# Two of the four weight sums in each paired-block product scheme move from VectorE to accumulating DMAs on the GpSimd queue, with new product, chunk and Pool ordering

A Trainium2 kernel in raw Bass, reviewed for correctness before it was run.

## The reference

~~~python
import math
import jax, jax.numpy as jnp
from jax import lax
import numpy as np
D_MODEL = 2048
BATCH = 1
SEQ = 256
DEPTH = 2
HEAD_DIM = 128
ATTN_HEADS = 12
ATTN_WIDTH = ATTN_HEADS * HEAD_DIM
DILATION_PATTERNS = ((128, 1), (512, 4), (2048, 16))
ATTN_BLOCK = 128
CONV_WIDTH = 1536
CONV_KERNEL = 3
RET_HEADS = 12
RET_HEAD_DIM = 128
RET_WIDTH = RET_HEADS * RET_HEAD_DIM
RET_CHUNK = 128
ROPE_BASE = 10000.0
NORM_EPS = 1e-6
IN_WIDTHS = (ATTN_WIDTH, ATTN_WIDTH, ATTN_WIDTH, ATTN_WIDTH,
             CONV_WIDTH, CONV_WIDTH, CONV_WIDTH, CONV_WIDTH,
             RET_WIDTH, RET_WIDTH, RET_WIDTH, RET_WIDTH,
             D_MODEL, D_MODEL, D_MODEL)
N_IN = sum(IN_WIDTHS)
kernel_name = "hybrid_dilated_conv_retention_gated_merge"
def rms_norm(x, g):
    xf = x.astype(jnp.float32)
    y = xf * lax.rsqrt(jnp.mean(xf * xf, axis=-1, keepdims=True) + NORM_EPS)
    return (y * g.astype(jnp.float32)).astype(x.dtype)
def dilated_pattern_attn(q, k, v, window, dil):
    B, S, H, E = q.shape
    n = S // dil
    w = window // dil
    blk = math.gcd(n, ATTN_BLOCK)
    nblk = n // blk
    qs = q.reshape(B, nblk, blk, dil, H, E)
    pad = ((0, 0), (w, 0), (0, 0), (0, 0), (0, 0))
    kp = jnp.pad(k.reshape(B, n, dil, H, E), pad)
    vp = jnp.pad(v.reshape(B, n, dil, H, E), pad)
    kidx = (jnp.arange(nblk) * blk)[:, None] + jnp.arange(blk + w)[None, :]
    kb = kp[:, kidx]
    vb = vp[:, kidx]
    qpos = (jnp.arange(nblk) * blk)[:, None] + jnp.arange(blk)[None, :]
    kpos = kidx - w
    dist = qpos[:, :, None] - kpos[:, None, :]
    mask = (kpos[:, None, :] >= 0) & (dist >= 0) & (dist <= w)
    s = jnp.einsum('bnqrhe,bnkrhe->bnrhqk', qs, kb) * (E ** -0.5)
    s = jnp.where(mask[None, :, None, None], s, -jnp.inf)
    m = jnp.max(s, axis=-1)
    p = jnp.exp(s - m[..., None])
    l = jnp.sum(p, axis=-1)
    o = jnp.einsum('bnrhqk,bnkrhe->bnqrhe', p, vb)
    m_t = m.transpose(0, 1, 4, 2, 3)
    l_t = l.transpose(0, 1, 4, 2, 3)
    o = (o / l_t[..., None]).reshape(B, S, H, E)
    lse = (m_t + jnp.log(l_t)).reshape(B, S, H)
    return o, lse
def dilated_mixture_attn(q, k, v):
    q = q.astype(jnp.float32); k = k.astype(jnp.float32); v = v.astype(jnp.float32)
    outs, lses = [], []
    for window, dil in DILATION_PATTERNS:
        o, lse = dilated_pattern_attn(q, k, v, window, dil)
        outs.append(o); lses.append(lse)
    alpha = jax.nn.softmax(jnp.stack(lses, 0), axis=0)
    return jnp.einsum('gbsh,gbshe->bshe', alpha, jnp.stack(outs, 0))
def causal_short_conv(u, w, b):
    K = w.shape[0]
    S = u.shape[1]
    up = jnp.pad(u, ((0, 0), (K - 1, 0), (0, 0)))
    y = b + w[K - 1] * u
    for j in range(K - 1):
        y = y + w[j] * up[:, j:j + S]
    return y
def rotary(x, pos):
    half = x.shape[-1] // 2
    inv_freq = ROPE_BASE ** (-jnp.arange(half, dtype=jnp.float32) / half)
    ang = pos[:, None] * inv_freq[None, :]
    cos = jnp.cos(ang)[None, :, None, :]
    sin = jnp.sin(ang)[None, :, None, :]
    x1, x2 = x[..., :half], x[..., half:]
    return jnp.concatenate([x1 * cos - x2 * sin, x1 * sin + x2 * cos], axis=-1)
def retention(q, k, v):
    B, S, H, E = q.shape
    C = RET_CHUNK
    nc = S // C
    pos = jnp.arange(S, dtype=jnp.float32)
    q = rotary(q.astype(jnp.float32), pos)
    k = rotary(k.astype(jnp.float32), pos) * (E ** -0.5)
    v = v.astype(jnp.float32)
    log_gamma = jnp.log1p(-jnp.exp2(-5.0 - jnp.arange(H, dtype=jnp.float32)))
    idx = jnp.arange(C, dtype=jnp.float32)
    rel = idx[:, None] - idx[None, :]
    decay_mask = jnp.where(rel[None] >= 0,
                           jnp.exp(jnp.maximum(rel, 0.0)[None] * log_gamma[:, None, None]), 0.0)
    q_decay = jnp.exp((idx + 1.0)[None, :] * log_gamma[:, None])[None, :, :, None]
    k_decay = jnp.exp((C - 1.0 - idx)[None, :] * log_gamma[:, None])[None, :, :, None]
    chunk_decay = jnp.exp(C * log_gamma)[None, :, None, None]
    def chunks(t):
        return t.reshape(B, nc, C, H, E).transpose(1, 0, 3, 2, 4)
    def step(state, inp):
        qi, ki, vi = inp
        inner = jnp.einsum('bhqe,bhke->bhqk', qi, ki) * decay_mask[None]
        o = jnp.einsum('bhqk,bhke->bhqe', inner, vi) \
            + jnp.einsum('bhqe,bhef->bhqf', qi, state) * q_decay
        state = state * chunk_decay + jnp.einsum('bhke,bhkf->bhef', ki * k_decay, vi)
        return state, o
    state0 = jnp.zeros((B, H, E, E), jnp.float32)
    _, o = lax.scan(step, state0, (chunks(q), chunks(k), chunks(v)))
    o = o.transpose(1, 0, 3, 2, 4).reshape(B, S, H, E)
    return o * lax.rsqrt(jnp.mean(o * o, axis=-1, keepdims=True) + NORM_EPS)
def hybrid_layer(x, pre_g, post_g, w_in, conv_w, conv_b, w_branch_a, w_branch_c, w_branch_r, w_out):
    B, S, _ = x.shape
    h = rms_norm(x, pre_g)
    proj = h @ w_in
    cuts, acc = [], 0
    for wdt in IN_WIDTHS[:-1]:
        acc += wdt
        cuts.append(acc)
    (q_a, k_a, v_a, z_a, u_c, b_c, c_c, z_c,
     q_r, k_r, v_r, z_r, g_a, g_c, g_r) = jnp.split(proj, cuts, axis=-1)
    ah = lambda t: t.reshape(B, S, ATTN_HEADS, HEAD_DIM)
    o_a = dilated_mixture_attn(ah(q_a), ah(k_a), ah(v_a)).reshape(B, S, ATTN_WIDTH).astype(x.dtype)
    o_a = o_a * jax.nn.silu(z_a)
    o_c = b_c * causal_short_conv(c_c * u_c, conv_w, conv_b) * jax.nn.silu(z_c)
    rh = lambda t: t.reshape(B, S, RET_HEADS, RET_HEAD_DIM)
    o_r = retention(rh(q_r), rh(k_r), rh(v_r)).reshape(B, S, RET_WIDTH).astype(x.dtype)
    o_r = o_r * jax.nn.silu(z_r)
    merged = (jax.nn.sigmoid(g_a) * (o_a @ w_branch_a)
              + jax.nn.sigmoid(g_c) * (o_c @ w_branch_c)
              + jax.nn.sigmoid(g_r) * (o_r @ w_branch_r))
    y = merged @ w_out
    return x + rms_norm(y, post_g)
def setup_inputs(seed: int = 0) -> dict:
    key = jax.random.key(seed)
    ks = jax.random.split(key, 11)
    f32 = jnp.float32
    x = jax.random.normal(ks[0], (BATCH, SEQ, D_MODEL), f32)
    pre_norm_g = 1.0 + 0.1 * jax.random.normal(ks[1], (DEPTH, D_MODEL), f32)
    post_norm_g = 1.0 + 0.1 * jax.random.normal(ks[2], (DEPTH, D_MODEL), f32)
    w_in = jax.random.normal(ks[3], (DEPTH, D_MODEL, N_IN), f32) * (D_MODEL ** -0.5)
    conv_w = jax.random.normal(ks[4], (DEPTH, CONV_KERNEL, CONV_WIDTH), f32) * (CONV_KERNEL ** -0.5)
    conv_b = 0.02 * jax.random.normal(ks[5], (DEPTH, CONV_WIDTH), f32)
    w_branch_a = jax.random.normal(ks[6], (DEPTH, ATTN_WIDTH, D_MODEL), f32) * (ATTN_WIDTH ** -0.5)
    w_branch_c = jax.random.normal(ks[7], (DEPTH, CONV_WIDTH, D_MODEL), f32) * (CONV_WIDTH ** -0.5)
    w_branch_r = jax.random.normal(ks[8], (DEPTH, RET_WIDTH, D_MODEL), f32) * (RET_WIDTH ** -0.5)
    w_out = jax.random.normal(ks[9], (DEPTH, D_MODEL, D_MODEL), f32) * (D_MODEL ** -0.5)
    return {"x": x, "pre_norm_g": pre_norm_g, "post_norm_g": post_norm_g, "w_in": w_in,
            "conv_w": conv_w, "conv_b": conv_b, "w_branch_a": w_branch_a,
            "w_branch_c": w_branch_c, "w_branch_r": w_branch_r, "w_out": w_out}
def reference(x, pre_norm_g, post_norm_g, w_in, conv_w, conv_b, w_branch_a, w_branch_c, w_branch_r, w_out):
    for layer in range(DEPTH):
        x = hybrid_layer(x, pre_norm_g[layer], post_norm_g[layer], w_in[layer],
                         conv_w[layer], conv_b[layer], w_branch_a[layer],
                         w_branch_c[layer], w_branch_r[layer], w_out[layer])
    return x
_drawn_inputs = setup_inputs
def setup_inputs(seed=0):
    import zlib
    import numpy as np
    out = dict(_drawn_inputs(seed))
    spreads = {}
    factors = {'conv_b': 3.398}
    for name, (base, spread) in spreads.items():
        noise = np.random.default_rng([zlib.crc32(name.encode()), seed]).standard_normal(out[name].shape)
        drawn = base * np.exp(spread * noise) if base else spread * noise
        out[name] = __import__('jax').numpy.asarray(drawn.astype(out[name].dtype))
    for name, factor in factors.items():
        out[name] = (out[name] * factor).astype(out[name].dtype)
    return out
~~~

## The kernel before

This version passed the check below.

Parts that the change does not touch are left out, as marked.

~~~python
import math
from contextlib import ExitStack
import numpy as np
import concourse.bass as bass
from concourse import mybir
F32 = mybir.dt.float32
F32R = mybir.dt.float32r
ALU = mybir.AluOpType
ACT = mybir.ActivationFunctionType
AX_X = mybir.AxisListType.X
P = 128
DEPTH = 2
D_MODEL = 2048
SEQ = 256
TILES = SEQ // P
WIDTH = 1536
HEADS = WIDTH // P
DILATIONS = ((128, 1), (512, 4), (2048, 16))
ROPE_BASE = 10000.0
EPS = 1e-6
COLS = 512
HPB = COLS // P
GROUPS = WIDTH // COLS
OUT_BLOCKS = D_MODEL // COLS
KT = D_MODEL // P
KT_MIX = WIDTH // P
CHUNK = 4
HALF = 2
RAW_SLOTS = 5
SPLIT_SLOTS = 4
SIDE_BANKS = 4
MIXERS = ("attention", "conv", "retention")
SECTION = {"attention": {"q": 0, "k": 1, "v": 2, "z": 3},
           "conv": {"u": 4, "b": 5, "c": 6, "z": 7},
           "retention": {"q": 8, "k": 9, "v": 10, "z": 11}}
ROLES = {"attention": "vqkz", "conv": "bzuc", "retention": "vqkz"}
GATES_AT = 12 * GROUPS
X_STEPS = TILES * KT // HPB
MERGE_TURNED = 2
PLAIN_TAIL = tuple(("gate", j) for j in range(OUT_BLOCKS)) + tuple(("branch", j) for j in range(OUT_BLOCKS))
TAIL = {"attention": PLAIN_TAIL, "conv": PLAIN_TAIL, "retention": PLAIN_TAIL}
PAIRED_GATES = {"attention": (2,), "conv": (2,), "retention": (2,)}
CONST_PARTS = (("ident", P), ("log_count", 3 * P), ("causal", 3 * P), ("cos", TILES * 64),
               ("sin", TILES * 64), ("neg_sin", TILES * 64), ("gamma_q", TILES * HEADS),
               ("gamma_v", TILES * HEADS))
CONST_AT, CONST_COLS = {}, 0
# ... lines 47 to 49 left out
PARAM_COLS = KT + 4 * KT_MIX
# ... lines 51 to 62 left out
    for j in range(OUT_BLOCKS):
        blocks.append(("w_out", COLS * j, KT, ("out", "", "", j)))
    return blocks
BLOCKS = layer_blocks()
NBLOCKS = len(BLOCKS)
PER_BLOCK_GROUP = len(ROLES["attention"])
MIXER_BLOCKS = PER_BLOCK_GROUP * GROUPS + 2 * OUT_BLOCKS
BLOCK_NO = {b[3]: n for n, b in enumerate(BLOCKS)}
def gate_block(mixer, j):
    return BLOCK_NO["gate", mixer, "", j]
def branch_block(mixer, j):
    return BLOCK_NO["branch", mixer, "", j]
def first_block(mixer, g):
    return MIXER_BLOCKS * MIXERS.index(mixer) + PER_BLOCK_GROUP * g
PAIRS = sorted([gate_block(m, j) for m in MIXERS for j in PAIRED_GATES[m]]
               + [first_block("conv", g) + 2 for g in range(GROUPS)])
GATE_PAIRS = [n for n in PAIRS if BLOCKS[n][3][0] == "gate"]
PAIR_OF = {n + i: n for n in PAIRS for i in range(2)}
PRODUCTS = {"p1": ((0, 0), None), "q5": ((0, 0), (1, 0)), "p6": ((0, 0), (1, 1)), "p7": ((1, 0), (1, 1)),
            "q3": ((1, 1), None), "p2": ((0, 1), None), "q4": ((0, 0), (0, 1))}
PAIR_ORDER = ("p1", 0, "q5", 0, "p6", 0, "p7", 0, "q3", 1, "p2", 1, "q4", 1, 1)
PAIR_CHUNK_ORDER = ((0, 0), (1, 0), (0, 2), (1, 1), (0, 3), (1, 2), (0, 1), (1, 3))
SUM_AFTER = {"q5": "p1", "p6": "q5", "p7": "p6", "q4": "p2"}
def layer_units():
    units, n = [], 0
    while n < NBLOCKS:
        if n in PAIRS:
            at = [2 * CHUNK, 2 * CHUNK]
            for step in PAIR_ORDER:
                if step in PRODUCTS:
                    units += [(step, n, part) for part in range(CHUNK // HALF)]
                else:
                    units.append(("half", n + step, at[step]))
                    at[step] += HALF
            n += 2
        else:
            units += [("half", n, k) for k in range(0, BLOCKS[n][2], HALF)]
            n += 1
    return units
UNITS = layer_units()
HALVES = len(UNITS)
# ... lines 104 to 106 left out
FIRST_HALF = [min(h for h, u in enumerate(UNITS) if touches(n, u)) for n in range(NBLOCKS)] + [HALVES]
LAST_HALF = [max(h for h, u in enumerate(UNITS) if touches(n, u)) for n in range(NBLOCKS)]
UNIT_AT = {u: h for h, u in enumerate(UNITS)}
FIRST_NORMAL = [min(h for h, u in enumerate(UNITS) if u[:2] == ("half", n)) for n in range(NBLOCKS)]
PAIRED = 2
PAIR_CHUNKS = PAIRED * KT // CHUNK
CROSSED = PAIRED * CHUNK // HALF
FINE = 3
# ... lines 115 to 129 left out
CHUNK_LIST = layer_chunks()
CHUNKS = len(CHUNK_LIST)
PAIRED_LIST = [(i % PAIRED, i // PAIRED) for i in range(PAIR_CHUNKS)] + CHUNK_LIST[PAIR_CHUNKS:]
def chunk_list(l):
    return CHUNK_LIST if l else PAIRED_LIST
def chunk_and_part(l, h):
    kind, n, at = place(l, h)
    if kind == "half":
        return chunk_list(l).index((n, at // CHUNK)), at % CHUNK // HALF
    (i, c), _added = PRODUCTS[kind]
    return CHUNK_LIST.index((n + i, c)), at
def last_use():
    uses = {}
    for l in range(DEPTH):
        for h in range(HALVES):
            i, _part = chunk_and_part(l, h)
            uses[l, i] = h
            kind, n, at = place(l, h)
            if kind in PRODUCTS and PRODUCTS[kind][1] is not None and at == 0:
                i, c = PRODUCTS[kind][1]
                uses[l, CHUNK_LIST.index((n + i, c))] = h
    return uses
LAST_USE = last_use()
def raw_slots():
    free_at, held, out = [None] * RAW_SLOTS, [0] * RAW_SLOTS, {}
    for l in range(DEPTH):
        for i in range(CHUNKS):
            s = min(range(RAW_SLOTS), key=lambda s: (free_at[s] is not None, free_at[s] or (0, 0), s))
            out[l, i] = s, held[s], free_at[s]
            free_at[s] = l, LAST_USE[l, i]
            held[s] += 1
    return out
SLOT_OF = raw_slots()
AHEAD = SPLIT_SLOTS
def split_before(j):
    return [0] if j == 0 else [2 * j - 1, 2 * j]
X_HALVES = 2 * OUT_BLOCKS - 1
EARLY = SPLIT_SLOTS
LAST = NBLOCKS - 1
X_ORDER = ((0, 0), (0, 1), (1, 0), (1, 1), (0, 2), (1, 2), (0, 3), (1, 3))
XT_PARTS = ((0, 1), (1, 2)) + tuple((k, k + HALF) for k in range(HALF, KT, HALF))
XT_BEHIND = {2: 1, 3: 2}
PIECES = 3
WARM = 4
assert NBLOCKS % 2 == 0
B = KT // HALF
SQ = 32
QUADS = P // SQ
TURNS = ((0, 3), (3, 6), (6, 9), (9, 12), (12, 14), (14, 16))
STARTS = [0]
for _kind, _n, _at in UNITS:
    STARTS.append(STARTS[-1] + (1 if _kind in PRODUCTS else TILES))
def unit_after(n, at):
    return next(h for h in range(HALVES) if STARTS[h] >= STARTS[FIRST_HALF[n]] + TILES * at)
def due(table, offset=0):
# ... lines 185 to 189 left out
    return out
def pieces(what, at):
    return [(what + str(i), at + i) for i in range(len(TURNS))]
PE_DUE = due({
# ... lines 194 to 196 left out
ACT_DUE = due({
# ... lines 198 to 203 left out
DVE_DUE = due({
# ... lines 205 to 210 left out
EVICT_DUE = {LAST_HALF[n] + AHEAD: n for n in range(NBLOCKS - 1)}
VALUES_LATE = 4
for _n in [first_block("attention", g) for g in range(1, GROUPS)]:
    EVICT_DUE[LAST_HALF[_n] + AHEAD + VALUES_LATE] = EVICT_DUE.pop(LAST_HALF[_n] + AHEAD)
SQUARES_FROM = B + 3
X_AFTER = {5: (0, 1), 6: (2, 3)}
EVICT_DUE[SQUARES_FROM + OUT_BLOCKS + 2] = EVICT_DUE.pop(LAST_HALF[0] + AHEAD)
MERGE_AT = [LAST_HALF[branch_block("retention", j)] + 1 for j in range(OUT_BLOCKS)]
MERGE_DUE = {MERGE_AT[j] + 2: j for j in range(MERGE_TURNED, OUT_BLOCKS)}
MERGE_DRAIN_DUE = {h + AHEAD: j for h, j in MERGE_DUE.items()}
MERGE_TURN_DUE = {MERGE_AT[j] + i + AHEAD: (j, i) for j in range(MERGE_TURNED) for i in range(len(TURNS))}
MERGE_LEAD_DUE = {MERGE_AT[j] + len(TURNS) + AHEAD: j for j in range(MERGE_TURNED)}
MERGE_TRAIL_DUE = {h + 1: j for h, j in MERGE_LEAD_DUE.items()}
RESIDUAL_DUE = FIRST_HALF[BLOCK_NO["out", "", "", 0]] + AHEAD + 1
def side_list():
    steps = [("x", t, j) for t, j in X_ORDER]
    for h, (kind, n, at) in enumerate(UNITS):
        if kind in ("p1", "q5") and at == 0:
            steps.append(("pair", kind, n))
        for what, mixer, g in PE_DUE.get(h, []):
            steps += [(what, mixer, g, i) for i in range(HPB if what == "scores" else HPB // 2)]
        if h in MERGE_DUE:
            steps += [("merge", MERGE_DUE[h], t) for t in range(TILES)]
    return steps
SIDE_LIST = side_list()
SIDE_STEPS = len(SIDE_LIST)
STEP = {key: m for m, key in enumerate(SIDE_LIST)}
READY_STEPS = [sum(key[0] != "pair" for key in SIDE_LIST[:m]) for m in range(SIDE_STEPS + 1)]
FORMS = {"p6": 0, "q3": 1, "p7": 2, "q5": 3}
FORM_STEPS = ("whole", "sums", "lead", "trail")
FORMS_FROM = 2 * B
PAIR_COPY_DUE = {UNIT_AT[kind, n, 1] + AHEAD: (kind, n) for n in PAIRS for kind in ("p1", "p6", "p7")}
PAIR_REST_DUE = {UNIT_AT[kind, n, 1] + AHEAD + 1: (kind, n) for n in PAIRS for kind in ("p6", "p7")}
SUM_DUE = {UNIT_AT[before, n, 1]: (kind, n) for n in PAIRS for kind, before in SUM_AFTER.items()}
def build(nc, x, xT, w_in, w_attention, w_conv, w_retention, w_out, post_g, params, consts, out):
    weights = {
        "w_in": w_in.rearrange("l (k p) n -> p (l k) n", p=P),
        "attention": w_attention.rearrange("l (k p) n -> p (l k) n", p=P),
        "conv": w_conv.rearrange("l (k p) n -> p (l k) n", p=P),
        "retention": w_retention.rearrange("l (k p) n -> p (l k) n", p=P),
        "w_out": w_out.rearrange("l (k p) n -> p (l k) n", p=P),
    }
    bounce = {what: nc.dram_tensor(f"bounce_{what}", (P, TILES * COLS), F32).ap() for what in ("q", "k", "z")}
    x_rows = x.rearrange("(t p) d -> p t d", p=P)
    out_rows = out.rearrange("(t p) d -> p t d", p=P)
    with ExitStack() as ctx:
        def sb(name, shape, dt=F32):
            return ctx.enter_context(nc.sbuf_tensor(name, shape, dt))
        def sem(name):
            return ctx.enter_context(nc.semaphore(name))
        raw = sb("raw", [P, RAW_SLOTS, CHUNK * COLS])
        w_lead = sb("w_lead", [P, SPLIT_SLOTS, HALF * COLS], F32R)
# ... lines 263 to 285 left out
        ps = [ctx.enter_context(nc.psum_tensor(f"ps{i}", [P, COLS], F32)) for i in range(8)]
# ... lines 287 to 354 left out
        probs_turned = sem("probs_turned")
        z_turned = sem("z_turned")
        o_squared = sem("o_squared")
        o_ssq_ready = sem("o_ssq_ready")
        o_mean = sem("o_mean")
        o_pow = sem("o_pow")
        o_rstd_ready = sem("o_rstd_ready")
        ret_gated = sem("ret_gated")
        out_lead = sem("out_lead")
        merged_ready = sem("merged_ready")
        merged_turned = sem("merged_turned")
        merged_trail = sem("merged_trail")
        y_squared = sem("y_squared")
        y_sum_ready = sem("y_sum_ready")
        y_rstd_ready = sem("y_rstd_ready")
        residual_out = sem("residual_out")
        output_out = sem("output_out")
        summed = sem("summed")
        form_summed = sem("form_summed")
        form_lead = sem("form_lead")
        form_trail = sem("form_trail")
        pair_copied = sem("pair_copied")
        pair_rest = sem("pair_rest")
        gate_ready = sem("gate_ready")
        sp_passed = sem("sp_passed")
        pool_passed = sem("pool_passed")
        def chunk_landed(l, i):
            slot, before, _free = SLOT_OF[l, i]
            return raw_in[slot], 16 * (before + 1)
        def split_done(l, h):
            return trail_ready, l * HALVES + h + 1
        def done_half(l, h):
            return half_done, l * HALVES + (SPLIT_SLOTS + h + 1)
        def done_block(l, n):
            if l == 0 and n < PAIRED:
                return done_half(l, max(h for h in range(FIRST_HALF[PAIRED]) if place(l, h)[1] == n))
            return done_half(l, LAST_HALF[n])
# ... lines 392 to 416 left out
        group_no = {(m, g): GROUPS * i + g for i, m in enumerate(MIXERS) for g in range(GROUPS)}
        sig_tiles = count(sig_ready, TILES * 3 * GROUPS)
        rotated_tiles = count(rotated, 2 * TILES * GROUPS)
        lead_steps = count(out_lead, TILES * 3 * GROUPS + TILES * OUT_BLOCKS)
        merged_tiles = count(merged_ready, 2 * TILES * OUT_BLOCKS)
        def turned(l, what, mixer, g):
            if what == "probs":
                return probs_turned, len(TURNS) * (l * GROUPS + g + 1)
            if what == "prod":
                return prod_turned, l * GROUPS + g + 1
            if what == "z":
                return z_turned, l * 3 * GROUPS + group_no[mixer, g] + 1
            i = GROUPS * (mixer == "retention") + g
            return {"q": q_turned, "k": k_turned}[what], l * 2 * GROUPS + i + 1
        def trips(l, what, mixer, g):
            if what == "k":
                return l * 2 * GROUPS + GROUPS * (mixer == "retention") + g + 1
            return l * 3 * GROUPS + group_no[mixer, g] + 1
        def pair_no(l, n):
            return l * len(PAIRS) + PAIRS.index(n)
        def gate_sigmoids(l, n):
            return gate_ready, TILES * (2 * (l * len(GATE_PAIRS) + GATE_PAIRS.index(PAIR_OF[n])) + n - PAIR_OF[n] + 1)
        def pair_tile(n, i, t):
            kind, _mixer, _role, j = BLOCKS[n][3]
            if kind == "gate":
                return gates[:, t, COLS * (j + i):COLS * (j + i + 1)]
            return quads((v_sb, q_sb)[i], t)
        def in_order(n, ap):
            return ap if BLOCKS[n][3][0] == "gate" else cut(ap)
        def merge_step(j, t):
            return STEP["merge", j, t]
        def lead_no(mixer, g, t):
            return TILES * group_no[mixer, g] + t + 1
        def merge_lead_no(j, t):
            return TILES * 3 * GROUPS + TILES * j + t + 1
        def bank(n, t):
            return ps[2 * (n % 2) + t]
# ... lines 454 to 477 left out
        def _(sp):
            def xT_load(part):
                a, b = XT_PARTS[part]
                if part in XT_BEHIND:
                    sp.wait_ge(xT_in[XT_BEHIND[part]], 16)
                sp.dma_start(xT_sb[:, a:b, :], xT[:, a:b, :]).then_inc(xT_in[part], 16)
            def raw_load(l, name, tiles, col, c, a, b, i, done):
                sp.dma_start(
                    raw[:, SLOT_OF[l, i][0], a * COLS:b * COLS].rearrange("p (k n) -> p k n", k=b - a),
                    weights[name][:, l * tiles + c * CHUNK + a:l * tiles + c * CHUNK + b, col:col + COLS],
                ).then_inc(done, 16)
            for l in range(DEPTH):
                for i, (n, c) in enumerate(chunk_list(l)):
# ... lines 491 to 514 left out
                    if free_at is not None:
                        sp.wait_ge(*split_done(*free_at))
                    elif i >= PIECES + 1:
                        sp.wait_ge(*split_done(0, PIECES - 1))
                    sp.sem_inc(sp_passed, 1)
                    raw_load(l, name, tiles, col, c, 0, CHUNK, i, raw_in[slot])
                    if l == 0 and i in X_AFTER:
                        for j in X_AFTER[i]:
                            cols = slice(COLS * j, COLS * (j + 1))
                            sp.dma_start(gates[:, :, cols], x_rows[:, :, cols]).then_inc(residual_in[j], 16)
            for t in range(TILES):
                for j in range(OUT_BLOCKS):
                    if t == 0 or j % 2 == 0:
                        cols = slice(COLS * j, COLS * (j + 1))
                        sp.wait_ge(*x_added(DEPTH, t, j))
                        sp.dma_start(out_rows[:, t, cols], gates[:, t, cols]).then_inc(output_out, 16)
            sp.wait_ge(output_out, 16 * TILES * OUT_BLOCKS)
        @block.gpsimd
        def _(pool):
            def wait(semaphore, value):
                pool.wait_ge(semaphore, value)
                pool.sem_inc(pool_passed, 1)
            def rstd(src, mean_sem, mean_value, dst, width, n):
                pool.tensor_scalar(dst, src, 1.0 / width, EPS, ALU.mult, ALU.add).then_inc(mean_sem, 1)
                pool.wait_ge(mean_sem, mean_value)
                return pool.tensor_tensor(dst, dst, exponent[:, 0:n], ALU.pow)
            pool.memset(exponent[:, :], -0.5).then_inc(zeroed, 1)
            for t in range(TILES):
                pool.memset(y_ssq[t][:, OUT_BLOCKS:], EPS).then_inc(zeroed, 1)
            pool.wait_ge(zeroed, 1 + TILES)
            pool.wait_ge(half_done, SPLIT_SLOTS + 6)
            pool.dma_start(cst[:, :], consts).then_inc(tables_in, 16)
            for l in range(DEPTH):
                for j in range(OUT_BLOCKS if l else 0):
                    cols = slice(COLS * j, COLS * (j + 1))
                    wait(*x_added(l, TILES - 1, j))
                    pool.dma_start(out_rows[:, :, cols], gates[:, :, cols]).then_inc(residual_out, 16)
                wait(x_sum_ready, l + 1)
                rstd(x_sum, x_mean, l + 1, x_rstd, D_MODEL, 2).then_inc(x_pow, 1)
                pool.wait_ge(x_pow, l + 1)
                pool.tensor_tensor(x_sq, x_rstd, x_rstd, ALU.mult).then_inc(x_rstd_ready, 1)
                for g in range(GROUPS):
                    wait(o_ssq_ready, l * GROUPS + (g + 1))
                    rstd(o_ssq, o_mean, l * GROUPS + (g + 1), o_rstd, P, 8).then_inc(o_pow, 1)
                    pool.wait_ge(o_pow, l * GROUPS + (g + 1))
                    by_tile = o_rstd.rearrange("p (h t) -> p h t", t=TILES)
                    pool.tensor_tensor(by_tile, by_tile, x_rstd.unsqueeze(1).to_broadcast((P, HPB, TILES)),
                                       ALU.mult).then_inc(o_rstd_ready, 1)
                pool.dma_start(post_gain, post_g[l:l + 1, :].to_broadcast((P, D_MODEL))).then_inc(post_gain_in, 16)
                for t in range(TILES):
                    wait(y_sum_ready, TILES * l + t + 1)
                    pool.tensor_tensor(y_rstd[:, t:t + 1], y_sum[:, t:t + 1], exponent[:, 0:1],
                                       ALU.pow).then_inc(y_rstd_ready, 1)
            pool.wait_ge(residual_out, 16 * OUT_BLOCKS * (DEPTH - 1))
        @block.tensor
        def _(pe):
            def transposes(l, m, sources):
                pe.wait_ge(*side_bank_free(l, m))
                for i, s in enumerate(sources):
                    last = pe.transpose(side(l, m)[:, head(i)], s, ident)
                last.then_inc(side_ready, 1)
            def side_steps(l, what, mixer, g):
                n0 = first_block(mixer, g)
                if what == "scores":
                    pe.wait_ge(*turned(l, "q", mixer, g))
                    pe.wait_ge(*turned(l, "k", mixer, g))
                    for h in range(HPB):
# ... lines 582 to 591 left out
                elif what == "values":
# ... lines 593 to 599 left out
                    for i in range(HPB // 2):
# ... lines 601 to 609 left out
                        last.then_inc(side_ready, 1)
            def wait_stationary(l, n, k, tiles):
                kind, mixer, _role, j = BLOCKS[n][3]
                if n == 0 and l == 0:
# ... lines 614 to 617 left out
                elif kind == "branch" and j == 0 and k == 0:
                    done = TILES * GROUPS * (MIXERS.index(mixer) + 1)
                    pe.wait_ge(out_trail, l * (TILES * GROUPS * len(MIXERS)) + done)
                elif kind == "out" and j == 0 and k % HPB == 0 and k // HPB < MERGE_TURNED:
                    pe.wait_ge(merged_trail, TILES * (MERGE_TURNED * l + k // HPB + 1))
                elif kind == "out" and j == 0 and k % HPB == 0:
                    for t in range(TILES):
                        pe.wait_ge(*step_drained(l, merge_step(k // HPB, t)))
            def product(l, h, what, n, part):
                slot = (l * HALVES + h) % SPLIT_SLOTS
                p_step, q_step, again = STEP["pair", "p1", n], STEP["pair", "q5", n], False
                if part == 0:
# ... lines 630 to 634 left out
                    elif what in ("p6", "p7"):
                        pe.wait_ge(pair_copied, 2 * pair_no(l, n) + 1 + (what == "p7"))
                    elif what == "q3":
                        pe.wait_ge(*bank_free(l, n + 1))
                pe.wait_ge(*split_done(l, h))
                if what in ("p1", "p6", "p7"):
                    acc, again = side(l, p_step), what != "p1"
# ... lines 642 to 659 left out
                last.then_inc(half_done, 1)
            def multiply(l, h, tiles=(0, 1), amid=None):
                what, n, k0 = place(l, h)
                if what in PRODUCTS:
# ... lines 664 to 669 left out
                begun = n in PAIR_OF and n != PAIR_OF[n]
                wait_stationary(l, n, k0, tiles)
                if first and not begun and tiles[0] == 0:
                    pe.wait_ge(*bank_free(l, n))
                if l == 0 and h < FINE:
                    pe.wait_ge(first_trail, h + 1)
                else:
                    pe.wait_ge(*split_done(l, h))
                for i in range(HALF):
                    if l == 0 and (n == 0 or h < FINE) and i > 0:
                        if n == 0:
                            wait_stationary(l, n, k0 + i, tiles)
                        pe.wait_ge(*split_done(l, h))
                    k = k0 + i
                    wl = w_lead[:, slot, i * COLS:(i + 1) * COLS]
# ... lines 685 to 728 left out
                x_step(l + 1, 0, 1)
                multiply(l, HALVES - 1, (1,))
                multiply(l + 1, 0, (0,))
                multiply(l + 1, 1, (0,))
                multiply(l + 1, 2, (0,), amid=(l + 1, 1, 0))
                multiply(l + 1, 3, (0,))
                x_step(l + 1, 1, 1)
                for h, (t, j) in enumerate(X_ORDER[EARLY:]):
                    multiply(l + 1, h, (1,))
                    x_step(l + 1, t, j)
        @block.scalar
        def _(act):
            def split_lead(l, h):
                what, n, _at = place(l, h)
                i, part = chunk_and_part(l, h)
                part = part * HALF * COLS
                if l == 0 and part == 0 and 0 < i < PIECES:
                    act.wait_ge(lead_half_in[i], 16)
                elif what in SUM_AFTER and part == 0:
                    act.wait_ge(summed, len(SUM_AFTER) * pair_no(l, n) + list(SUM_AFTER).index(what) + 1)
                elif part == 0 or (l == 0 and i < PIECES):
                    act.wait_ge(*chunk_landed(l, i))
                act.wait_ge(half_done, l * HALVES + (h + 1))
                if l == 0 and h < FINE:
                    for k in range(HALF):
                        cols = slice(k * COLS, (k + 1) * COLS)
                        act.activation(w_lead[:, h, cols], raw[:, i, part + k * COLS:part + (k + 1) * COLS],
                                       ACT.Copy).then_inc(lead_ready if k == HALF - 1 else first_lead, 1)
                    return
                act.activation(w_lead[:, (l * HALVES + h) % SPLIT_SLOTS, :], raw[:, SLOT_OF[l, i][0], part:part + HALF * COLS],
                               ACT.Copy).then_inc(lead_ready, 1)
            def evict(l, n):
                kind, mixer, role, j = BLOCKS[n][3]
                if n == 0:
                    act.wait_ge(x_rstd_ready, l + 1)
                if kind == "mix":
                    copy_to = {("attention", "v"): v_sb, ("attention", "q"): q_sb, ("attention", "k"): k_sb,
                               ("conv", "b"): k_sb}.get((mixer, role))
                    if copy_to is not None:
                        act.wait_ge(*done_block(l, n))
                        before = {("attention", "v"): j - 1}.get((mixer, role), -1)
                        if before >= 0:
                            act.wait_ge(*step_ready(l, STEP["values", "attention", before, HPB // 2 - 1]))
                        for t in range(TILES):
                            if role in "qkub":
# ... lines 774 to 776 left out
                            else:
                                act.activation(copy_to[:, t, :], bank(n, t)[:, :], ACT.Copy,
                                               scale=x_rstd[:, t:t + 1]).then_inc(evicted[n % 2], 1)
                    elif role == "z":
                        act.wait_ge(*done_block(l, n))
                        for t in range(TILES):
                            act.activation(quads(z_sb, t), cut(bank(n, t)[:, :]), ACT.Sigmoid,
                                           scale=x_rstd[:, t:t + 1]).then_inc(sig_ready, 1)
                elif kind == "gate" and n in PAIR_OF:
                    act.wait_ge(*moved_out(l, n))
                    for t in range(TILES):
                        cols = slice(COLS * j, COLS * (j + 1))
                        act.activation(gates[:, t, cols], gates[:, t, cols], ACT.Sigmoid,
                                       scale=x_rstd[:, t:t + 1]).then_inc(gate_ready, 1)
                elif kind == "gate":
                    act.wait_ge(*done_block(l, n))
# ... lines 793 to 795 left out
                    for t in range(TILES):
                        act.activation(gates[:, t, COLS * j:COLS * (j + 1)], bank(n, t)[:, :],
                                       ACT.Sigmoid, scale=x_rstd[:, t:t + 1]).then_inc(evicted[n % 2], 1)
                elif kind == "out":
                    act.wait_ge(*done_block(l, n))
                    for t in range(TILES):
                        square_y(l, n, t)
            def pair_copy(l, what, n):
# ... lines 804 to 810 left out
                elif what == "p1" and MIXERS.index(mixer) == 1:
                    for before in range(j, j + 2):
                        act.wait_ge(*moved_out(l, branch_block(MIXERS[0], before)))
                elif what == "p1" and mixer == MIXERS[0] and j == 0 and l > 0:
                    act.wait_ge(residual_out, l * (16 * OUT_BLOCKS))
# ... lines 816 to 834 left out
            def send_away(l, what, mixer, g):
# ... lines 836 to 844 left out
                elif mixer == "retention":
                    act.wait_ge(*rotated_tiles(l, TILES * (2 * g + "qk".index(what) + 1)))
                elif what == "prod":
                    act.wait_ge(conv_joined, l * (TILES * GROUPS) + TILES * (g + 1))
# ... lines 849 to 895 left out
            def xT_lead_of(k):
                for part, (a, _b) in enumerate(XT_PARTS):
                    if k == a:
                        act.wait_ge(xT_in[part], 16)
                act.activation(hT_lead[:, k, :], xT_sb[:, k, :], ACT.Copy,
                               scale=pre_gain(0, k)).then_inc(xT_lead, 1)
# ... lines 902 to 905 left out
            for l in range(DEPTH):
# ... lines 907 to 932 left out
                for h in range(X_HALVES if l else 1, HALVES + AHEAD):
# ... lines 934 to 967 left out
                    if h in MERGE_LEAD_DUE:
                        j = MERGE_LEAD_DUE[h]
                        act.wait_ge(merged_turned, len(TURNS) * (MERGE_TURNED * l + j + 1))
                        for t in range(TILES):
                            act.activation(hT_lead[:, HPB * j:HPB * (j + 1), tok(t)], (kT, qT)[j % 2][:, :, tok(t)],
# ... lines 973 to 986 left out
        def _(dve):
            def split_trail(l, h):
# ... lines 989 to 991 left out
                if l == 0 and h < FINE:
# ... lines 993 to 1001 left out
                    return
                dve.wait_ge(lead_ready, l * HALVES + (h + 1))
                dve.tensor_tensor(w_trail[:, s, :], raw[:, SLOT_OF[l, i][0], part:part + HALF * COLS],
                                  w_lead[:, s, :].bitcast(F32), ALU.subtract).then_inc(trail_ready, 1)
            def chunk_sum(l, what, n):
                into, added = [CHUNK_LIST.index((n + i, c)) for i, c in PRODUCTS[what]]
                dst = raw[:, SLOT_OF[l, into][0], :]
                dve.wait_ge(*split_done(l, UNIT_AT[SUM_AFTER[what], n, CHUNK // HALF - 1]))
                dve.wait_ge(*chunk_landed(l, into))
                dve.wait_ge(*chunk_landed(l, added))
                dve.tensor_tensor(dst, dst, raw[:, SLOT_OF[l, added][0], :], ALU.add).then_inc(summed, 1)
            def pair_rest_of(l, what, n):
                p_step, q_step = STEP["pair", "p1", n], STEP["pair", "q5", n]
                i, t = {"p6": (1, 0), "p7": (0, 1)}[what]
                if what == "p6":
                    dve.wait_ge(*done_product(l, "q5", n))
                    dve.wait_ge(pair_copied, 2 * pair_no(l, n) + 2)
                else:
                    dve.wait_ge(*step_drained(l, p_step))
# ... lines 1021 to 1026 left out
            def form_work(l, what):
                f11, f12, f21, f22 = [forms[:, f] for f in range(len(FORMS))]
                if what == "whole":
                    for t in range(TILES):
                        k = slice(0, 2 * CHUNK)
                        dve.tensor_tensor(forms[:, 2 * t:2 * t + 2].rearrange("p f k s -> p (f k) s"),
                                          hT_lead[:, k, tok(t)].bitcast(F32), hT_trail[:, k, tok(t)].bitcast(F32),
                                          ALU.add).then_inc(form_summed, 1)
                elif what == "sums":
                    dve.wait_ge(form_summed, 5 * l + 2)
# ... lines 1037 to 1040 left out
                    dve.wait_ge(form_summed, 5 * l + 4)
                    dve.tensor_tensor(f12, f12, f11, ALU.add).then_inc(form_summed, 1)
                elif what == "trail":
                    for t in range(TILES):
# ... lines 1045 to 1047 left out
            def rotate(l, n, g, role):
                dst = q_sb if role == "q" else k_sb
                dve.wait_ge(*done_block(l, n))
                for t in range(TILES):
                    src = bank(n, t)[:, :].rearrange("p (h s f) -> p h s f", h=HPB, s=2)
                    sin_part = work2[:, 1, :].rearrange("p (h s f) -> p h s f", h=HPB, s=2)
                    if t > 0:
                        dve.wait_ge(*rotated_tiles(l, TILES * (2 * g + "qk".index(role)) + t))
                    for s in range(2):
                        table = rope["neg_sin" if s == 0 else "sin"][:, t, :]
# ... lines 1058 to 1061 left out
                    dve.scalar_tensor_tensor(
                        work2[:, 0, :].rearrange("p (h f) -> p h f", f=64),
                        bank(n, t)[:, :].rearrange("p (h f) -> p h f", f=64), x_rstd[:, t:t + 1], cos,
                        ALU.mult, ALU.mult).then_inc(evicted[n % 2], 1)
                    dve.wait_ge(evicted[n % 2], l * (TILES * NBLOCKS // 2) + (TILES * (n // 2 + 1) + t + 1))
                    dve.tensor_tensor(quads(dst, t), cut(work2[:, 0, :]), cut(work2[:, 1, :]),
                                      ALU.add).then_inc(rotated, 1)
            def evict(l, n):
                kind, mixer, role, j = BLOCKS[n][3]
# ... lines 1071 to 1073 left out
                if kind == "mix" and role == "z":
                    for t in range(TILES):
                        dve.wait_ge(*sig_tiles(l, TILES * group_no[mixer, j] + t + 1))
                        dve.tensor_tensor(quads(z_sb, t), cut(bank(n, t)[:, :]), quads(z_sb, t),
                                          ALU.mult).then_inc(evicted[n % 2], 1)
                elif kind == "mix" and mixer == "retention" and role in "qk":
                    rotate(l, n, j, role)
                elif kind == "mix" and mixer == "retention":
                    dve.wait_ge(*done_block(l, n))
                    for t in range(TILES):
                        gv = gamma_v[:, HPB * j:HPB * (j + 1), t].unsqueeze(2).to_broadcast((P, HPB, P))
                        dve.scalar_tensor_tensor(heads4(v_sb[:, t, :]), heads4(bank(n, t)[:, :]),
                                                 x_rstd[:, t:t + 1], gv, ALU.mult, ALU.mult).then_inc(evicted[n % 2], 1)
                elif n in PAIR_OF:
                    dve.wait_ge(*done_block(l, n))
                    if n == PAIR_OF[n]:
                        dve.wait_ge(pair_copied, 2 * pair_no(l, n) + 2)
                    else:
                        dve.wait_ge(pair_rest, pair_no(l, n - 1) + 1)
                    dve.wait_ge(*step_drained(l, STEP["pair", "p1" if n == PAIR_OF[n] else "q5", PAIR_OF[n]]))
                    for t in range(TILES):
                        tile = pair_tile(PAIR_OF[n], n - PAIR_OF[n], t)
                        dve.tensor_tensor(tile, in_order(n, bank(n, t)[:, :]), tile, ALU.add).then_inc(evicted[n % 2], 1)
                    if role == "c":
                        dve.wait_ge(*moved_out(l, n - 1))
                        dve.wait_ge(*moved_out(l, n))
                        for t in range(TILES):
                            dve.scalar_tensor_tensor(quads(q_sb, t), quads(v_sb, t), x_sq[:, t:t + 1], quads(q_sb, t),
                                                     ALU.mult, ALU.mult).then_inc(conv_joined, 1)
                elif kind == "branch":
                    b = MIXERS.index(mixer)
# ... lines 1105 to 1111 left out
                    for t in range(TILES):
                        dst = merged if b == 0 else gates
                        dve.tensor_tensor(dst[:, t, cols], bank(n, t)[:, :], gates[:, t, cols],
                                          ALU.mult).then_inc(evicted[n % 2], 1)
                    if b > 0:
                        dve.wait_ge(*moved_out(l, n))
                        for t in range(TILES):
                            dve.tensor_tensor(merged[:, t, cols], merged[:, t, cols], gates[:, t, cols],
                                              ALU.add).then_inc(merged_ready, 1)
                elif kind == "out":
                    if j == 0:
# ... lines 1123 to 1413 left out
def kernel(x, pre_norm_g, post_norm_g, w_in, conv_w, conv_b, w_branch_a, w_branch_c, w_branch_r, w_out):
# ... lines 1415 to 1430 left out
    aps = [nc.dram_tensor(k, v.shape, mybir.dt.from_np(v.dtype), kind="ExternalInput").ap()
           for k, v in arrays.items()]
    out = nc.dram_tensor("out", (SEQ, D_MODEL), F32, kind="ExternalOutput").ap()
# ... lines 1434 to 1437 left out
~~~

## The change

Each pair of column blocks is computed with seven products, four of which use sums of weight chunks. The change makes the "q5" and "p7" sums by accumulating DMA from DRAM into the raw chunk already held in SBUF, so VectorE keeps only "p6" and "q4" and the chunk (1, 0) is no longer loaded on its own. The products are reordered so that ordinary halves run while each transfer is in flight. The Pool program is re-threaded over the layer's units so that transfers and retention norms are issued in schedule order.

~~~diff
--- before.py
+++ after.py
@@ -77,13 +77,14 @@
 PAIRS = sorted([gate_block(m, j) for m in MIXERS for j in PAIRED_GATES[m]]
                + [first_block("conv", g) + 2 for g in range(GROUPS)])
 GATE_PAIRS = [n for n in PAIRS if BLOCKS[n][3][0] == "gate"]
 PAIR_OF = {n + i: n for n in PAIRS for i in range(2)}
-PRODUCTS = {"p1": ((0, 0), None), "q5": ((0, 0), (1, 0)), "p6": ((0, 0), (1, 1)), "p7": ((1, 0), (1, 1)),
+PRODUCTS = {"p1": ((0, 0), None), "q5": ((0, 0), (1, 0)), "p6": ((0, 0), (1, 1)), "p7": ((1, 1), (1, 0)),
             "q3": ((1, 1), None), "p2": ((0, 1), None), "q4": ((0, 0), (0, 1))}
-PAIR_ORDER = ("p1", 0, "q5", 0, "p6", 0, "p7", 0, "q3", 1, "p2", 1, "q4", 1, 1)
-PAIR_CHUNK_ORDER = ((0, 0), (1, 0), (0, 2), (1, 1), (0, 3), (1, 2), (0, 1), (1, 3))
-SUM_AFTER = {"q5": "p1", "p6": "q5", "p7": "p6", "q4": "p2"}
+SUMMED_BY_DVE, SUMMED_BY_DMA = ("p6", "q4"), ("q5", "p7")
+PAIR_ORDER = ("p1", "q3", 0, 0, 0, 0, "q5", "p2", "p6", 1, 1, "q4", "p7", 1, 1)
+PAIR_CHUNK_ORDER = ((0, 0), (1, 1), (0, 2), (0, 3), (0, 1), (1, 2), (1, 3))
+SUM_AFTER = {"q5": "p1", "p6": "q5", "q4": "p6", "p7": "q5"}
 def layer_units():
     units, n = [], 0
     while n < NBLOCKS:
         if n in PAIRS:
@@ -144,9 +145,9 @@
         for h in range(HALVES):
             i, _part = chunk_and_part(l, h)
             uses[l, i] = h
             kind, n, at = place(l, h)
-            if kind in PRODUCTS and PRODUCTS[kind][1] is not None and at == 0:
+            if kind in SUMMED_BY_DVE and at == 0:
                 i, c = PRODUCTS[kind][1]
                 uses[l, CHUNK_LIST.index((n + i, c))] = h
     return uses
 LAST_USE = last_use()
@@ -239,10 +240,12 @@
 FORMS = {"p6": 0, "q3": 1, "p7": 2, "q5": 3}
 FORM_STEPS = ("whole", "sums", "lead", "trail")
 FORMS_FROM = 2 * B
 PAIR_COPY_DUE = {UNIT_AT[kind, n, 1] + AHEAD: (kind, n) for n in PAIRS for kind in ("p1", "p6", "p7")}
-PAIR_REST_DUE = {UNIT_AT[kind, n, 1] + AHEAD + 1: (kind, n) for n in PAIRS for kind in ("p6", "p7")}
-SUM_DUE = {UNIT_AT[before, n, 1]: (kind, n) for n in PAIRS for kind, before in SUM_AFTER.items()}
+PAIR_REST_DUE = {UNIT_AT[kind, n, 1] + AHEAD + (kind == "p6"): (kind, n) for n in PAIRS for kind in ("p6", "p7")}
+SUM_DUE = {UNIT_AT[SUM_AFTER[kind], n, 1]: (kind, n) for n in PAIRS for kind in SUMMED_BY_DVE}
+TRANSFER_DUE = {UNIT_AT[SUM_AFTER[kind], n, 1]: (kind, n) for n in PAIRS for kind in SUMMED_BY_DMA}
+NORM_DUE = {h: g for h, dues in DVE_DUE.items() for what, _mixer, g in dues if what == "norm"}
 def build(nc, x, xT, w_in, w_attention, w_conv, w_retention, w_out, post_g, params, consts, out):
     weights = {
         "w_in": w_in.rearrange("l (k p) n -> p (l k) n", p=P),
         "attention": w_attention.rearrange("l (k p) n -> p (l k) n", p=P),
@@ -369,8 +372,9 @@
         y_rstd_ready = sem("y_rstd_ready")
         residual_out = sem("residual_out")
         output_out = sem("output_out")
         summed = sem("summed")
+        sum_in = sem("sum_in")
         form_summed = sem("form_summed")
         form_lead = sem("form_lead")
         form_trail = sem("form_trail")
         pair_copied = sem("pair_copied")
@@ -431,8 +435,12 @@
         def trips(l, what, mixer, g):
             if what == "k":
                 return l * 2 * GROUPS + GROUPS * (mixer == "retention") + g + 1
             return l * 3 * GROUPS + group_no[mixer, g] + 1
+        def sum_made(l, kind, n):
+            return summed, len(SUMMED_BY_DVE) * pair_no(l, n) + SUMMED_BY_DVE.index(kind) + 1
+        def sum_landed(l, kind, n):
+            return sum_in, 16 * (len(SUMMED_BY_DMA) * pair_no(l, n) + SUMMED_BY_DMA.index(kind) + 1)
         def pair_no(l, n):
             return l * len(PAIRS) + PAIRS.index(n)
         def gate_sigmoids(l, n):
             return gate_ready, TILES * (2 * (l * len(GATE_PAIRS) + GATE_PAIRS.index(PAIR_OF[n])) + n - PAIR_OF[n] + 1)
@@ -537,8 +545,20 @@
             def rstd(src, mean_sem, mean_value, dst, width, n):
                 pool.tensor_scalar(dst, src, 1.0 / width, EPS, ALU.mult, ALU.add).then_inc(mean_sem, 1)
                 pool.wait_ge(mean_sem, mean_value)
                 return pool.tensor_tensor(dst, dst, exponent[:, 0:n], ALU.pow)
+            def transfer_sum(l, what, n):
+                (i, c), (added, row) = PRODUCTS[what]
+                name, col, tiles, _what = BLOCKS[n + added]
+                slot = SLOT_OF[l, CHUNK_LIST.index((n + i, c))][0]
+                if what == "q5":
+                    wait(*split_done(l, UNIT_AT["p1", n, CHUNK // HALF - 1]))
+                else:
+                    wait(*split_done(l, UNIT_AT["q3", n, CHUNK // HALF - 1]))
+                    wait(*sum_made(l, "p6", n))
+                at = l * tiles + row * CHUNK
+                pool.dma_start(raw[:, slot, :].rearrange("p (k n) -> p k n", k=CHUNK),
+                               weights[name][:, at:at + CHUNK, col:col + COLS], accum_op=ALU.add).then_inc(sum_in, 16)
             pool.memset(exponent[:, :], -0.5).then_inc(zeroed, 1)
             for t in range(TILES):
                 pool.memset(y_ssq[t][:, OUT_BLOCKS:], EPS).then_inc(zeroed, 1)
             pool.wait_ge(zeroed, 1 + TILES)
@@ -552,16 +572,21 @@
                 wait(x_sum_ready, l + 1)
                 rstd(x_sum, x_mean, l + 1, x_rstd, D_MODEL, 2).then_inc(x_pow, 1)
                 pool.wait_ge(x_pow, l + 1)
                 pool.tensor_tensor(x_sq, x_rstd, x_rstd, ALU.mult).then_inc(x_rstd_ready, 1)
-                for g in range(GROUPS):
-                    wait(o_ssq_ready, l * GROUPS + (g + 1))
-                    rstd(o_ssq, o_mean, l * GROUPS + (g + 1), o_rstd, P, 8).then_inc(o_pow, 1)
-                    pool.wait_ge(o_pow, l * GROUPS + (g + 1))
-                    by_tile = o_rstd.rearrange("p (h t) -> p h t", t=TILES)
-                    pool.tensor_tensor(by_tile, by_tile, x_rstd.unsqueeze(1).to_broadcast((P, HPB, TILES)),
-                                       ALU.mult).then_inc(o_rstd_ready, 1)
-                pool.dma_start(post_gain, post_g[l:l + 1, :].to_broadcast((P, D_MODEL))).then_inc(post_gain_in, 16)
+                for h in range(HALVES):
+                    if h in TRANSFER_DUE:
+                        transfer_sum(l, *TRANSFER_DUE[h])
+                    if h in NORM_DUE:
+                        g = NORM_DUE[h]
+                        wait(o_ssq_ready, l * GROUPS + (g + 1))
+                        rstd(o_ssq, o_mean, l * GROUPS + (g + 1), o_rstd, P, 8).then_inc(o_pow, 1)
+                        pool.wait_ge(o_pow, l * GROUPS + (g + 1))
+                        by_tile = o_rstd.rearrange("p (h t) -> p h t", t=TILES)
+                        pool.tensor_tensor(by_tile, by_tile, x_rstd.unsqueeze(1).to_broadcast((P, HPB, TILES)),
+                                           ALU.mult).then_inc(o_rstd_ready, 1)
+                        if g == GROUPS - 1:
+                            pool.dma_start(post_gain, post_g[l:l + 1, :].to_broadcast((P, D_MODEL))).then_inc(post_gain_in, 16)
                 for t in range(TILES):
                     wait(y_sum_ready, TILES * l + t + 1)
                     pool.tensor_tensor(y_rstd[:, t:t + 1], y_sum[:, t:t + 1], exponent[:, 0:1],
                                        ALU.pow).then_inc(y_rstd_ready, 1)
@@ -743,10 +768,12 @@
                 i, part = chunk_and_part(l, h)
                 part = part * HALF * COLS
                 if l == 0 and part == 0 and 0 < i < PIECES:
                     act.wait_ge(lead_half_in[i], 16)
-                elif what in SUM_AFTER and part == 0:
-                    act.wait_ge(summed, len(SUM_AFTER) * pair_no(l, n) + list(SUM_AFTER).index(what) + 1)
+                elif what in SUMMED_BY_DVE and part == 0:
+                    act.wait_ge(*sum_made(l, what, n))
+                elif what in SUMMED_BY_DMA and part == 0:
+                    act.wait_ge(*sum_landed(l, what, n))
                 elif part == 0 or (l == 0 and i < PIECES):
                     act.wait_ge(*chunk_landed(l, i))
                 act.wait_ge(half_done, l * HALVES + (h + 1))
                 if l == 0 and h < FINE:
~~~

## The check

The check is the build for the chip, then a run in the instruction-level simulator with its race detector on. The run must end, and the outputs must be finite and agree with the reference within bounds. The ways it can end:

A. it passes
B. a data race: two accesses to the same memory (SBUF, PSUM or DRAM) that nothing orders, a PSUM bank conflict among them
C. a semaphore race: a wait that different increments can meet, or an increment or clear that is not ordered with a wait and can change what the wait sees
D. deadlock or hang: instructions wait on each other for ever, whether the build finds the cycle, the simulator stops, or the run times out
E. NaN or inf turns up in an output or on the way
F. wrong values: finite, but they differ from the reference by more than the check allows
G. a read of memory that was never written or still holds another tile's data, or an access out of bounds
H. the build refuses the kernel: no space, an operand or instruction that the hardware rules do not allow, or a check of the builder such as low-precision accumulation
I. the chip stops the program with an error

## The review, before the run

**Algebra.** Chunk (0,0) becomes B11, then B11+B12 (q5), then +B22 (p6), then +B21 (q4). Chunk (1,1) serves q3 as B22, then becomes B22+B12 for p7, the same sum as before. `at = l * tiles + row * CHUNK` with row 0 and `BLOCKS[n + added]` selects (1,0) both times. No remaining reader needs (1,0) in `raw`.

**Numbering.** With the pair's first unit as 0: p1 0-1, q3 2-3, block n 4-7, q5 8-9, p2 10-11, p6 12-13, block n+1 14-15, q4 16-17, p7 18-19, block n+1 20-21. That is still 22 units, so `HALVES` and the half counters keep their values.

**q5 transfer.** It waits `split_done` of p1 part 1. VectorE's trail follows `lead_ready`, so both ScalarE's and VectorE's reads of (0,0) are over. ScalarE reads the sum only after `sum_landed`. VectorE follows through `lead_ready`, and p6's `chunk_sum` follows q5's split. Ordered.

**p7 transfer.** It overwrites (1,1), read by q3's split and by p6's sum. It waits for both, with `split_done` of q3 part 1 and `sum_made(l, "p6", n)`. Ordered.

**Counts.** `summed` rises p6 then q4, matching `SUMMED_BY_DVE`. `sum_in` rises by 16 per transfer, q5 then p7. p7's transfer is issued after p6's sum, which already depends on ScalarE's wait for q5. The next pair's q5 follows that pair's p1, after ScalarE waited for p7. Two transfers never share `sum_in` in flight.

**Raw slots.** Last uses are (0,2) 5, (0,3) 7, (1,2) 15, (0,1) 16, (0,0) 17, (1,1) 19, (1,3) 21. The five slots hold (0,0), (1,1), (0,2), (0,3), (0,1); (1,2) and (1,3) reuse the slots freed at 5 and 7. No load waits on a later load. (0,1)'s last use at q4 part 0 follows the q4 sum.

**PSUM.** q3 starts bank (n+1, 0) earlier and waits `bank_free(l, n + 1)`. Block n-1's eviction is due at unit 3 and needs only unit -1, so PE stalls but does not lock. p2 and q4 still come after block n's halves. The p-bank is now held until iteration 23. The side ring has four banks; two value steps plus the two pair steps still fit.

**Forms.** q3 now precedes q5 as the first form product. If the explicit `form_trail` wait sits only in q5's branch, q3's `split_done` still follows the earlier form work in VectorE order.

**Pool order.** Transfers and norms go by unit number. q5's transfer needs only unit 1's split. A lock would arise if VectorE waited for a norm's result ahead of the split or sum that a transfer before that norm on Pool waits for. `NORM_DUE` also relies on "norm" being a retention-only entry.

**Least trusted place.** p7's copy (19+4), its rest (now 19+4) and block n's eviction all fall due at iteration 23, assuming products count as touching both blocks. Formerly copy, rest and eviction were at 14, 15 and 23. Two loop orders outside the excerpt now matter.

- ScalarE must copy before `evict(l, n)`. Otherwise a gate pair locks: ScalarE waits `moved_out`, while VectorE waits `step_drained`.
- VectorE must run the rest before evicting, since the eviction adds a bank into the tile the rest appears to read. Changing the rest's due from +1 to `(kind == "p6")` makes sense only if rest precedes eviction.

The rest's read and the eviction's write then follow each other on VectorE without a wait that covers the read. `form_work` seems to do the same already: three results, but only two increments before `5 * l + 4`.

**Legality.** The Trainium skill's DMA page ties accumulation to the GpSimd queue, which is used. Both sides are fp32, 128 partitions, in runs of 512 elements, and the destination names each element once. Numerics are the same fp32 additions.

Chances: A 70%, B 9%, C 2%, D 10%, E 1%, F 4%, G 1%, H 2%, I 1%.

Forecast: A

## The result

The version passed the check. It also gave the right result on a Trainium2 chip.

## An earlier try

An earlier version of this change failed with a data race:

~~~text
RaceCondition: Single-core race (core 0)
READ(vq_sb) without proper synchronization with prior op WRITE(vq_sb) which is DVE instruction #380, but this READ is only synchronized with DVE instructions through #375.
Prior Instruction I-19336 : DVE TensorTensor out=[dt.float32@vq_sb_set+128:[[2048, 128], [256, 4], [1, 128]]] in=[dt.float32@ps1_set:[[512, 128], [32, 4], [128, 4], [1, 32]], dt.float32@vq_sb_set+128:[[2048, 128], [256, 4], [1, 128]]] op=AluOpType.add  update:S[evicted0]++1
Current Instruction I-19340 : DVE TensorTensor wait:S[drained0]>=7 out=[dt.float32@vq_sb_set+1152:[[2048, 128], [256, 4], [1, 128]]] in=[dt.float32@ps5_set:[[512, 128], [32, 4], [128, 4], [1, 32]], dt.float32@vq_sb_set+128:[[2048, 128], [256, 4], [1, 128]]] op=AluOpType.subtract  update:S[drained1]++1
~~~

From that version to this one:

~~~diff
--- before.py
+++ after.py
@@ -235,19 +235,19 @@
     return steps
 SIDE_LIST = side_list()
 SIDE_STEPS = len(SIDE_LIST)
 STEP = {key: m for m, key in enumerate(SIDE_LIST)}
 READY_STEPS = [sum(key[0] != "pair" for key in SIDE_LIST[:m]) for m in range(SIDE_STEPS + 1)]
 FORMS = {"p6": 0, "q3": 1, "p7": 2, "q5": 3}
 FORM_STEPS = ("whole", "sums", "lead", "trail")
 FORMS_FROM = 2 * B
 PAIR_COPY_DUE = {UNIT_AT[kind, n, 1] + AHEAD: (kind, n) for n in PAIRS for kind in ("p1", "p6", "p7")}
-PAIR_REST_DUE = {UNIT_AT[kind, n, 1] + AHEAD + 1: (kind, n) for n in PAIRS for kind in ("p6", "p7")}
+PAIR_REST_DUE = {UNIT_AT[kind, n, 1] + AHEAD + (kind == "p6"): (kind, n) for n in PAIRS for kind in ("p6", "p7")}
 SUM_DUE = {UNIT_AT[SUM_AFTER[kind], n, 1]: (kind, n) for n in PAIRS for kind in SUMMED_BY_DVE}
 TRANSFER_DUE = {UNIT_AT[SUM_AFTER[kind], n, 1]: (kind, n) for n in PAIRS for kind in SUMMED_BY_DMA}
 NORM_DUE = {h: g for h, dues in DVE_DUE.items() for what, _mixer, g in dues if what == "norm"}
 def build(nc, x, xT, w_in, w_attention, w_conv, w_retention, w_out, post_g, params, consts, out):
     weights = {
         "w_in": w_in.rearrange("l (k p) n -> p (l k) n", p=P),
         "attention": w_attention.rearrange("l (k p) n -> p (l k) n", p=P),
         "conv": w_conv.rearrange("l (k p) n -> p (l k) n", p=P),
         "retention": w_retention.rearrange("l (k p) n -> p (l k) n", p=P),
~~~

## Which parts matter

Each of these was run through the same check:

- the change without its part at lines 556 to 748 (from `for g in range(GROUPS):`) of the kernel before: deadlocked ("DeadlockException: Deadlock detected! / simulate(): machine quiescent with 44 timeline(s) still parked — deadlock: /   core 0 I-1521: parked on SemWait { wait: SyncWait { sync_type: semaphore, id: 176, ant_name: Some("o_ssq_ready"), wait_mode: sem_ge_imm, wait_value: Some(1), wait_reg: None }, receive_overhead_ns: 8 }")

## Why

**The tightest place: p7's rest against block n's eviction.** Both run on VectorE and both use the pair tile (i, t) = (0, 1).
- With the pair's first unit as 0, p7 fills units 18 and 19. Its rest falls due at 19 + 4 = 23 under `+ (kind == "p6")`.
- Block n's eviction is also due at 23, if a product counts as touching both blocks. The definition of `touches` is left out.
- The eviction writes `dve.tensor_tensor(tile, in_order(n, bank(n, t)[:, :]), tile, ALU.add)`.

The earlier try kept `AHEAD + 1` for both kinds, so p7's rest came at 24. Its tool text shows that order: the add from ps1 into `vq_sb` at offset 128 (I-19336), then a subtract reading offset 128 (I-19340) whose only printed wait is `drained0`.

The previous kernel ran rest before eviction, by the same count at 15 and 23. A wait alone would therefore have cured the race but left the bank added into the operand. That is inferred and was not run.

In this version the rest reads first. The remaining hazard is a write after a read on VectorE with no wait between that covers the read, which the detector did not report here. The loop order inside iteration 23 is left out; the pass shows that it is workable.

**p7's transfer into chunk (1, 1).** Before p7's own split, three things use the loaded bytes: q3's split, p6's sum, and then the accumulate. `wait(*split_done(l, UNIT_AT["q3", n, CHUNK // HALF - 1]))` covers the first and `wait(*sum_made(l, "p6", n))` the second. Without the second wait, p6 could read chunk (1, 1) with (1, 0) already added (not run).

**q5's transfer into chunk (0, 0).** It waits for p1's last `split_done`. VectorE's trail follows `lead_ready`, so that one wait covers both readers. ScalarE reads the sum only after `sum_landed`.

**`sum_in`.** The targets are 16 · (2p + 1) for q5 and 16 · (2p + 2) for p7. p7's transfer follows p6's sum, which follows q5's split, which follows q5's landing. The next pair's q5 follows splits that come after p7's landing. Two transfers never share the count in flight.

**Pool loop and ScalarE waits belong together.** The run without lines 556 to 748 drops both.
- ScalarE, at the first pair's q5 (unit 8), then asks for `summed` ≥ 4 · 0 + 1.
- VectorE's first `summed` increment is p6's sum. It stands after a wait for unit 9's split, and ScalarE comes to unit 9 only after unit 8.
- So ScalarE waits for a sum that itself needs ScalarE's next unit.

The printed wait on `o_ssq_ready` ≥ 1 is Pool's first norm, a retention step. The first pair is an attention gate pair, so Pool is downstream. The cycle is read from the code; the tool line names only the Pool wait.

**Chunk list.** Restricting `last_use` to `SUMMED_BY_DVE` matters because (1, 0) is no longer in `PAIR_CHUNK_ORDER`. The old condition would look it up in `CHUNK_LIST` and find no such entry (not run).

**Not settled.** No run separates the Pool loop from the ScalarE waits, drops one transfer wait, or issues all norms before the transfers. How near the unit-ordered Pool queue comes to a lock is not shown, because `DVE_DUE` is left out.

## On a chip

The version also gave the right result on a Trainium2 chip, so that question is closed for the timing of that run. The Trainium skill's DMA page says the accumulate reads its destination and writes it later, and that another DMA's write landing in between is lost. Here the code's waits before each transfer and on `sum_landed` keep the chunk's visible readers and writers apart.

## The review in hindsight

The forecast was right. The deciding step was the recount of due units: it found copy, rest and eviction together at iteration 23 where they had been at 14, 15 and 23, and named that the least trusted place. From the changed line it then reasoned that `(kind == "p6")` "makes sense only if rest precedes eviction". The earlier try bears this out: with the rest one iteration later, the detector stopped on exactly that pair of VectorE instructions.

The ScalarE side was also put correctly: with evict ahead of copy, ScalarE would wait on `moved_out` while VectorE waits on `step_drained`. The pass shows that order does not occur.

One weakness is small. The aside that `form_work` "seems to do the same already: three results, but only two increments" rests on lines that are left out, so it cannot be checked here. The read and the write after it have no wait between that covers the read, and the pair was not reported in this run; that does not need the precedent.

## What to carry to other kernels

When products or stages are reordered, recompute every due time derived from them and look for steps that used to be iterations apart and now coincide or swap. In the earlier try one leftover `+ 1` turned a read before an overwrite into a read after it. When the producer of a value moves to another engine, move its issue and the consumer's wait together: the run that kept the old Pool loop and the old `summed` counts deadlocked. Before an accumulating DMA, list every reader of the destination's old value and every other writer of those bytes, and find a wait for each, since the Trainium skill's DMA page says nothing holds those bytes during the accumulate.
